# A change to a kernel

A Trainium2 kernel in raw Bass. Each change is traced through the code before it is run; then its result is given, and at the end why.

## The inputs

From the reference program:

~~~python
D_MODEL = 1024
BATCH = 1
SEQ = 512
DEPTH = 1
D_PLE = 256
HEAD_DIM = 64
ROPE_DIM = HEAD_DIM // 4
ROPE_THETA = 500000.0
N_HEADS_A = 8
N_HEADS_B = 8
WIDTH_A = N_HEADS_A * HEAD_DIM
WIDTH_B = N_HEADS_B * HEAD_DIM
N_IDX_HEADS = 8
IDX_DIM = 64
TOPK_MAX = 256
Q_BLOCK = 128
EPS = 1e-6
NEG = -1e30
SPLITS = (WIDTH_A, HEAD_DIM, HEAD_DIM, WIDTH_A,
          N_IDX_HEADS * IDX_DIM, IDX_DIM, N_IDX_HEADS,
          WIDTH_B, WIDTH_B, WIDTH_B, N_HEADS_B, WIDTH_B)
D_IN = sum(SPLITS)
DEPTH_2 = 2
GRID_W = 64
CTX_LEN = 256
D_MIX = D_MODEL
BRANCH_W = D_MIX // 2
A_HEADS = 8
A_QK = BRANCH_W // (2 * A_HEADS)
A_V = 2 * A_QK
CONV_W = 3
C_HEADS = 8
C_HEAD_DIM = BRANCH_W // C_HEADS
NA_KH = 8
NA_KW = 16
D_GROUPS = 8
D_GROUP_W = BRANCH_W // D_GROUPS
ROPE_BASE = 10000.0
N_EVEN = (DEPTH_2 + 1) // 2
N_ODD = DEPTH_2 // 2
EVEN_IN = 8 * BRANCH_W
ODD_IN = 6 * BRANCH_W
_drawn_inputs = setup_inputs
def setup_inputs(seed=0):
    out = dict(first_inputs(seed))
    for name, value in second_inputs(seed + 1).items():
        if name != "x":
            out[name + "_2"] = value
    return out
def setup_inputs(seed=0):
    import zlib
    import numpy as np
    out = dict(_drawn_inputs(seed))
    spreads = {}
    factors = {'g_post': 13.034,
     'g_ple': 17.108,
     'lam_a_2': 64.0,
     'subln_a_2': 34.301,
     'rpb_c_2': 38.17,
     'b_mod_2': 7.485,
     'norm_pre_2': 2.787,
     'norm_post_2': 3.896}
    for name, (base, spread) in spreads.items():
        noise = np.random.default_rng([zlib.crc32(name.encode()), seed]).standard_normal(out[name].shape)
        drawn = base * np.exp(spread * noise) if base else spread * noise
        out[name] = __import__('jax').numpy.asarray(drawn.astype(out[name].dtype))
    for name, factor in factors.items():
        out[name] = (out[name] * factor).astype(out[name].dtype)
    return out
~~~

## The kernel

This version passes the check below. Parts that the changes do not touch are left out, as marked.

~~~python
from contextlib import ExitStack
import numpy as np
import concourse.bass as bass
from concourse import mybir
F32 = mybir.dt.float32
F32R = mybir.dt.float32r
ALU = mybir.AluOpType
ACT = mybir.ActivationFunctionType
AX = mybir.AxisListType
P = 128
S = 512
L = 256
D = 1024
NK = D // P
ST = S // P
LT = L // P
HEADS = 8
TOPK = S // 4
EPS = 1e-6
NEG = -1e30
# ... lines 21 to 35 left out
GUEST = {host: mod for host, mod in zip(HOSTS, MODS)}
# ... lines 37 to 46 left out
COL = {}
# ... lines 48 to 57 left out
    ident = np.eye(P)
# ... lines 59 to 90 left out
def lay_out(a):
# ... lines 92 to 143 left out
    bias = np.full((HEADS, 2, 64, 14, 64), NEG, f)
# ... lines 145 to 158 left out
class Attention:
    def __init__(self, tiles, keys, maps, wide):
        self.tiles, self.keys, self.maps, self.wide = tiles, keys, maps, wide
        self.duos = [(pair, t) for pair in range(HEADS // 2) for t in range(tiles)]
        self.steps = 2 * len(self.duos)
    def tile(self, i):
        return self.duos[i // 2][1]
    def next_preps(self, i):
        pair, at = divmod(i, 2 * self.tiles)
        at -= 2 * self.tiles - 2 if self.maps == 2 else 2
        return (pair + 1, at) if at in (0, 1) and pair + 1 < HEADS // 2 else None
def build(nc, dram, out):
    with ExitStack() as ctx:
        def sb(name, shape, dt=F32):
            return ctx.enter_context(nc.sbuf_tensor(name, shape, dt))
        def sem(name):
            return ctx.enter_context(nc.semaphore(name))
        XH, XL = (sb(n, [P, NK, S], F32R) for n in ("x_high", "x_low"))
        CH, CL = (sb(n, [P, NK, L], F32R) for n in ("ctx_high", "ctx_low"))
        BH, BL = (sb(n, [P, 4, S], F32R) for n in ("b_high", "b_low"))
        KH, KL = (sb(n, [P, 4, S + L], F32R) for n in ("k_high", "k_low"))
        QM = sb("q_masked", [P, 4, 2, S], F32R)
        CT = sb("decay", [HEADS, 2, S], F32R)
        MASKR = sb("mask_r", [P, 2, P], F32R)
        WH, WL = (sb(n, [P, ROOM, 512], F32R) for n in ("w_high", "w_low"))
        RAW = sb("w_raw", [P, 2, 4, 512])
        MX = sb("mod_x", [P, NK, 4], F32R)
        SQC = sb("squares_sb", [P, len(SQ), P])
        TAB = sb("tables_sb", [P, 2, S])
        COLS = sb("cols_sb", [P, N_COLS])
        SEL = sb("sel_sb", [4, 2 + 2 * P])
        SM = sb("small", [P, 96])
        MC = sb("mod_cols", [P, 2, 16, 2])
        MROW, GROW = (sb(n, [4, 2, 512]) for n in ("mod_rows", "gate_rows"))
        LAM = sb("lam_sb", [P, 4 * 32])
        AR_COLS = 12352
        AR = sb("arena", [P, AR_COLS])
        CHA, CLA = (t[:, :, :].rearrange("p (a two) n -> p a (two n)", two=2) for t in (CH, CL))
        def arena(at, *shape):
            n = int(np.prod(shape))
            assert at + n <= AR_COLS, (at, shape)
            v = AR[:, at:at + n]
            if len(shape) == 2:
                v = v.rearrange("p (a b) -> p a b", a=shape[0])
            if len(shape) == 3:
                v = v.rearrange("p (a b c) -> p a b c", a=shape[0], b=shape[1])
            return v
        PS = ctx.enter_context(nc.psum_tensor("psum", [P, 8 * 512], F32))
        BANK = [PS[:, 512 * b:512 * b + 512] for b in range(8)]
        square = lambda name: SQC[:, SQ[name], :]
        col = lambda name, k=0: COLS[:, COL[name][0] + k:COL[name][0] + k + 1]
        ident = square("ident")
# ... lines 211 to 215 left out
        def sig(name):
            if name not in named:
                named[name] = sem(name)
            return named[name]
        def tile_in(t):
            return sig(f"x_in{t}" if t < ST else f"ctx_in{t - ST}")
        before, begun = {}, {}
        def stage(kind, name, n):
            if (kind, name) not in begun:
                begun[kind, name] = before.get(kind, 0)
# ... lines 226 to 231 stand in the diff
            eng.wait_ge(bank_full[b], n + 1)
            return BANK[b]
        def consumed(eng, key):
            b, n = fills[key]
            eng.wait_ge(bank_free[b], n + 1)
        def frees(ins, key):
            ins.then_inc(bank_free[fills[key][0]], 1)
# ... lines 239 to 273 left out
        A_X = arena(0, ST, D)
# ... lines 275 to 280 left out
        A_WI = arena(7712, 4, 8)
        A_QI = arena(7744, 4, S)
        A_SCW = arena(7744, 3, S)
        A_SC = arena(9792, 3, S)
        A_R = arena(11328, 2, S)
        A_KF = arena(3328, 2, S)
# ... lines 287 to 297 left out
        M_O = arena(0, ST, D)
        M_X = arena(4096, ST, D)
        M_PIN = arena(8192, ST, 256)
# ... lines 301 to 309 stand in the diff
        E_QCP = arena(2048, 2, S)
        E_V = arena(3072, LT + ST, 512)
        E_KF = arena(6144, 4, S)
        E_R = arena(8192, 2, S)
        E_P = arena(6144, 4, S + L)
        E_PT = arena(9216, 4, S + L)
# ... lines 316 to 321 left out
        pair = lambda t: t.rearrange("p (a n) -> p a n", a=2)
        E_ROW = arena(3072, 2, D)
        E_BROW, E_NROW = arena(9216, D), arena(10240, D)
        E_O = arena(6144, ST + LT, D)
        E_X = arena(0, 3, D)
# ... lines 327 to 336 left out
        N_ROW = arena(2048, D)
        N_BROW, N_NROW = arena(4096, D), arena(5120, D)
        N_O = arena(8192, ST, D)
        N_X = arena(3072, 3, D)
        gate_row = lambda layer, i: (MROW if layer else GROW)[:, i % 2, :]
        PAIR_BIAS = lambda h: N_B[:, h % 2, :]
# ... lines 343 to 345 left out
        def _(pe):
# ... lines 347 to 360 left out
            def next_bank(key):
                turn[0] += 1
                return open_bank(key, (turn[0] - 1) % 8)
            def fills_bank(mm, key):
                mm.then_inc(bank_full[fills[key][0]], 1)
            used, tied = [0], {}
            by_k = lambda hi, lo, n: [(hi[:, k, :], lo[:, k, :]) for k in range(n)]
            X, C, B, CA, MXS = (by_k(*p) for p in ((XH, XL, NK), (CH, CL, NK), (BH, BL, 4), (CHA, CLA, 4), (MX, MX, NK)))
            split = lambda name: lambda k: pe.wait_ge(sig(name), k + 1)
            turned = lambda name: lambda k: consumed(pe, (name, k))
            due = []
            def unit(chunk, k, x, c=None):
# ... lines 373 to 377 left out
                for i, (kind, j, a, b) in enumerate(spec):
                    key = (chunk, i)
                    acc = next_bank(key) if k == 0 else BANK[fills[key][0]]
                    hi, lo = (c if kind.endswith("c") else x)[k]
# ... lines 382 to 398 left out
                    for n, (l, r) in enumerate(passes):
                        mm = pe.matmul(o, l, r, start=(k == 0 and n == 0 and kind != "fc"),
# ... lines 401 to 403 left out
                if k < len(units) - 1:
                    used[0] += 1
                    mm.then_inc(w_used, 1)
# ... lines 407 to 410 left out
            def turn_due():
                while due:
                    layer, i = due.pop()
                    consumed(pe, (f"mod{layer}_{i}", 0))
                    acc = next_bank(("modT", layer, i))
                    for j in range(4):
                        mm = pe.matmul(acc[:, 2 * j:2 * j + 2], MROW[:, i % 2, P * j:P * j + P], SEL[:, 0:2],
                                       start=True, stop=True)
                    fills_bank(mm, ("modT", layer, i))
            def gemm(chunk, x, c=None, ready=None):
                n = len(UNITS[chunk])
                for k in range(n):
                    if ready:
                        ready(k)
                    unit(chunk, k, x, c)
                    if chunk in GUEST:
                        unit("mod%d_%d" % GUEST[chunk], k, MXS)
                    if k == min(3, n - 2):
                        turn_due()
                if chunk in GUEST and GUEST[chunk][1] < 4:
                    due.append(GUEST[chunk])
            def turns(name, tiles, src, n_k):
# ... lines 433 to 440 stand in the diff
                    acc = next_bank((name, i))
                    fills_bank(pe.matmul(acc[:, :], square(perm), q, start=True, stop=True), (name, i))
            def scores(key, bank, prep, t, kh, kl, extra=()):
                pe.wait_ge(sig("qm"), prep + 1)
                qh, ql = (QM[:, slot_of(prep), n, P * t:P * t + P] for n in range(2))
                n_keys = kh.shape[-1]
                acc = (open_bank if n_keys <= 512 else open_two)(key, bank)
                for c0 in range(0, n_keys, 512):
                    part = slice(c0, min(c0 + 512, n_keys))
                    passes = [(qh, kh[:, part], c0), (ql, kh[:, part], c0), (qh, kl[:, part], c0), *extra]
                    for n, (l, r, c) in enumerate(passes):
                        mm = pe.matmul(acc[:, c:c + r.shape[-1]], l, r, start=n == 0, stop=n == len(passes) - 1)
                fills_bank(mm, key)
                qm_last[prep] = key
            def attention(name, keys_of, v_of, p_of, pt_of, extra=lambda head, t, w: ()):
# ... lines 456 to 462 left out
                def turn(i):
# ... lines 464 to 467 left out
                    for c in range(0, n, 4):
                        key = (name, "T", i, c)
                        acc = open_bank(key, 4 + (i % 2 if a.wide <= 512 else c // 4))
                        for kt in range(c, min(n, c + 4)):
                            mm = pe.transpose(acc[:, P * (kt - c):P * (kt - c) + P],
                                              p_of(i)[:, P * kt:P * kt + P], ident)
                        fills_bank(mm, key)
                def values(i):
# ... lines 476 to 486 left out
                    acc = BANK[fills[key][0]]
                    for kt in range(*((0, middle) if half == 0 else (middle, n))):
                        for hh in range(2):
                            mm = pe.matmul(acc[64 * hh:64 * hh + 64, 0:P], v_of(2 * pr + hh, kt),
# ... lines 491 to 507 left out
                        values(i)
                        score(i + lead, 1)
                turn(a.steps - 1)
                for i in range(a.steps, a.steps + 3):
# ... lines 512 to 518 stand in the diff
            rotate("rope_a", ROPE_A, "perm_a")
            pe.wait_ge(sig("ki_split"), 1)
            for h in range(HEADS):
                for t in range(1, ST):
# ... lines 523 to 537 left out
            def decay(head, t, w):
                one = MASKR[0:HEADS, 0, head:head + 1].broadcast_to((HEADS, P))
# ... lines 540 to 546 left out
            gemm("ma1", X)
            gemm("ba0", CA, ready=split("oa_lo"))
            gemm("ba1", CA)
            gemm("mb0", X)
            gemm("mb1", X)
            gemm("bb0", B, ready=split("ob_lo"))
            gemm("bb1", B)
# ... lines 554 to 565 stand in the diff
                for i in (4, 5):
                    consumed(pe, (f"mod{layer}_{i}", 0))
                    for v in range(2 - layer):
                        key = ("modG", layer, i, v)
# ... lines 570 to 580 stand in the diff
            gemm("e_v", X, C)
            pe.wait_ge(sig("ke_lo"), 4)
            for j in range(2):
                consumed(pe, ("e_k", 4 + j))
            for i in range(ST + LT):
# ... lines 586 to 591 left out
            for i in range(6):
                pe.wait_ge(sig("sq"), i + 1)
                acc = next_bank(("ms", i))
                fills_bank(pe.matmul(acc[:, :], square("ones_blk"), E_SQ[:, i, :], start=True, stop=True),
                           ("ms", i))
            for chunk in ("e_ga", "cb", "ub", "bb", "gc"):
                gemm(chunk, X, C)
            gate_rows(0)
            mixed = [(BH[:, k, :], BL[:, k, :]) for k in range(4)] + X[4:]
# ... lines 601 to 612 stand in the diff
                consumed(pe, ("n_k", i))
            for i in range(ST + LT):
                consumed(pe, ("n_v", i))
            attention("n", keys, lambda head, kt: N_V[:, kt, 64 * head:64 * head + 64],
                      lambda i: N_P[:, i % 3, :], lambda d, hh, kt: N_PT[:, 2 * (d % 2) + hh, P * kt:P * kt + P])
            for chunk in ("gn", "ud", "gd"):
                gemm(chunk, X)
            gemm("dft0", B, ready=turned("ud"))
            gemm("dft1", B)
            for j in range(4):
                for i in range(2):
                    consumed(pe, (f"dft{i}", j))
                acc = next_bank(("fmix", j))
# ... lines 626 to 642 left out
        def _(sp):
# ... lines 644 to 646 left out
            sp.dma_start(COLS[:, :], dram["cols"]).then_inc(sig("consts_in"), 16)
            sp.dma_start(TAB[:, :, :], dram["tables"][0:2].rearrange("a p n -> p a n")).then_inc(sig("consts_in"), 16)
            sp.dma_start(SEL[:, :], dram["sel"]).then_inc(sig("consts_in"), 16)
            sp.dma_start(LAM[:, :], dram["lam"].broadcast_to((P, P))).then_inc(sig("consts_in"), 16)
            for g in range(N_GRANULES):
# ... lines 652 to 654 left out
                sp.dma_start(RAW[:, g % 2, :, :].rearrange("p a n -> p (a n)"),
                             dram["stream"][g]).then_inc(raw_in[g % 2], 16)
        SSQ, NEGMAX, ROWSUM, RINV, TOP8 = 0, 16, 24, 32, 40
        scr = lambda c, n=1: SM[:, c:c + n]
        @block.scalar
        def _(act):
            at = [0]
            def high(upto):
                while at[0] <= min(upto, N_UNITS - 1):
# ... lines 664 to 668 left out
                    act.copy(WH[:, u % ROOM, :], RAW[:, (u // 4) % 2, u % 4, :]).then_inc(w_hi, 1)
                    at[0] += 1
            def ahead(chunk):
                high(UNITS[chunk][-1] + ROOM - 1)
            def link(ins):
                n = act_step[0] = act_step[0] + 1
# ... lines 675 to 687 stand in the diff
                   .then_inc(root_made, 1)
            def guest_rows(host):
                layer, i = GUEST[host]
                key = (f"mod{layer}_{i}", 0)
                ps = filled(act, key)
                if (layer, i) in ((0, 4), (0, 5)):
# ... lines 694 to 701 left out
            def prep(name, head, m, q, mask, width=S):
# ... lines 703 to 705 left out
                act.activation(QM[:, slot_of(p), 0, 0:width], q, ACT.Copy, scale=mask).then_inc(sig("qm_hi"), 1)
# ... lines 707 to 711 left out
            for n in range(2):
                act.copy(MASKR[:, n, :], SQC[:, n, :]).then_inc(sig("mask_r"), 1)
# ... lines 714 to 836 left out
            for half, name in enumerate(("ma", "mb")):
# ... lines 838 to 844 left out
                for c in range(2):
                    ahead(f"{('ba', 'bb')[half]}{c}")
                    if half:
                        for j in range(4 * c, 4 * c + 4):
                            act.wait_ge(sig("mrg"), j + 1)
                            act.copy(XH[:, j, :], M_MG[:, 8 + j, :]).then_inc(sig("mrg_hi"), 1)
            act.wait_ge(sig("mrg_lo"), 8)
            for t in range(ST):
                act.dma_start(M_X[:, t, :], dram["x"][P * t:P * t + P, :]).then_inc(sig(f"x_in{t}"), 16)
            act.dma_start(M_PIN[:, :, :], dram["p"].rearrange("(t p) n -> p t n", p=P)).then_inc(sig("p_in"), 16)
            for r, v in enumerate((M_GPOST, M_GPLE)):
                act.dma_start(v, dram["rows"][r:r + 1, :].broadcast_to((P, D))).then_inc(sig("norm_rows_in"), 16)
# ... lines 857 to 865 left out
                consumed(act, ("wo1", t))
            rms("o", ST, lambda t: M_O[:, t, :], o_ready, M_JUNK)
            for k in range(2):
# ... lines 869 to 874 stand in the diff
                    ps = filled(act, (f"ple{c}", t))
                    frees(act.copy(M_O[:, t, 512 * c:512 * c + 512], ps[:, :]), (f"ple{c}", t))
# ... lines 877 to 883 stand in the diff
                    ps = filled(act, (f"pg{c}", t))
                    if i >= 2:
                        act.wait_ge(sig("ge"), i - 1)
# ... lines 887 to 906 stand in the diff
                ps = filled(act, ("e_q", i))
                q = E_QT[:, i, :] if i < 4 else E_QCP[:, i - 4, :]
                frees(act.activation(q, ps[:, :], ACT.Copy, scale=32 ** -0.5), ("e_q", i))
            ahead("e_k")
            for i in range(6):
# ... lines 912 to 914 left out
                else:
                    p = 2 * (i - 4)
                    act.copy(KH[:, p:p + 2, 0:L], pair(ps)).then_inc(sig("kc_hi"), 1)
# ... lines 918 to 921 left out
            for j in range(4):
                act.wait_ge(sig("rope_e_out"), 5 + j)
                act.copy(KH[:, j, L:L + S], E_KF[:, j, :]).then_inc(sig("ke_hi"), 1)
            def exps_two(name):
                def f(i, t, m):
# ... lines 927 to 931 left out
                    frees(act.activation(E_P[:, 2 * (i % 2) + m, 0:w], PS[:, 512 * b:512 * b + w], ACT.Exp,
                                         bias=scr(NEGMAX + c), accum_out=scr(ROWSUM + c)), key)
# ... lines 934 to 975 left out
            act.dma_start(E_BROW, dram["rows"][4:5, :].broadcast_to((P, D))).then_inc(sig("gate_rows0_in"), 16)
            act.dma_start(E_NROW, dram["rows"][2:3, :].broadcast_to((P, D))).then_inc(sig("gate_rows0_in"), 16)
            act.wait_ge(sig("x2_out"), 16 * ST)
            for t in range(3):
                src = dram["x2"][P * t:P * t + P, :]
                act.dma_start(E_X[:, t, :], src).then_inc(tile_in(t), 16)
            act.wait_ge(sig("row0"), 4)
            ahead("eo0")
            for c in range(2):
                if c:
                    ahead("eo1")
                for t in range(ST + LT - 2 * c):
                    ps = filled(act, (f"eo{c}", t))
                    frees(act.copy(E_O[:, t, 512 * c:512 * c + 512], ps[:, :]), (f"eo{c}", t))
            def e_ready(t):
# ... lines 991 to 1014 stand in the diff
                p = 2 * (i - 4)
                hi, k = (KH[:, i, 0:S], ps) if i < 4 else (KH[:, p:p + 2, S:S + L], pair(ps))
                act.copy(hi, k).then_inc(sig("nk_hi"), 1)
# ... lines 1018 to 1021 left out
            def exps_n(i, t, m):
# ... lines 1023 to 1030 left out
                if t == ST - 1 and i // (2 * ST) + 1 < HEADS // 2:
                    h = 2 * (i // (2 * ST)) + hh
                    act.dma_start(PAIR_BIAS(h), dram["bias"][h + 2]).then_inc(sig(f"bias_in{hh}"), 16)
# ... lines 1034 to 1039 left out
            for j in range(4):
                act.wait_ge(sig("gn_g"), j + 1)
                act.copy(KH[:, j, 0:S], N_QT[:, j, :]).then_inc(sig("nix_hi"), 1)
# ... lines 1043 to 1056 left out
            for j in range(4):
                consumed(act, ("fmix", j))
                act.copy(XH[:, 4 + j, :], N_Y[:, j, :]).then_inc(sig("nix_hi"), 1)
            act.wait_ge(sig("nix_lo"), 8)
            act.dma_start(N_BROW, dram["rows"][5:6, :].broadcast_to((P, D))).then_inc(sig("gate_rows1_in"), 16)
            act.dma_start(N_NROW, dram["rows"][3:4, :].broadcast_to((P, D))).then_inc(sig("gate_rows1_in"), 16)
            act.wait_ge(sig("row1"), 2)
            for t in range(3):
                act.dma_start(N_X[:, t, :], dram["x3"][P * t:P * t + P, :]).then_inc(sig(f"x_in{t}"), 16)
            act.dma_start(N_QT[:, 0:2, :].rearrange("p a n -> p (a n)"), dram["x3"][P * 3:P * 4, :]).then_inc(sig("x_in3"), 16)
# ... lines 1067 to 1075 left out
            for t in range(ST):
                act.wait_ge(sig("x4"), t + 1)
                act.dma_start(out[P * t:P * t + P, :], N_O[:, t, :]).then_inc(sig("stored"), 16)
            act.wait_ge(sig("stored"), 16 * ST)
        @block.vector
        def _(dve):
            dve_step = [0]
            def link(ins):
# ... lines 1084 to 1093 stand in the diff
                qm = QM[:, slot_of(p), :, 0:width]
                dve.scalar_tensor_tensor(qm[:, 1, :], q, mask, qm[:, 0, :].bitcast(F32), ALU.mult,
                                         ALU.subtract).then_inc(sig("qm"), 1)
            def low(out, x, hi, hi_name, n):
                dve.wait_ge(sig(hi_name), n)
                return dve.tensor_tensor(out, x, hi.bitcast(F32), ALU.subtract)
            rms("x", ST)
            for t in range(ST):
                dve.wait_ge(sig(f"x_in{t}"), 16)
                dve.tensor_scalar(A_X[:, t, :], A_X[:, t, :], scr(SSQ + t), None, ALU.mult).then_inc(sig("xn"), 1)
# ... lines 1104 to 1134 left out
            for i, (q, src) in enumerate(ROPE_A):
# ... lines 1136 to 1139 left out
                if i == 1:
                    for n in range(2):
                        dve.wait_ge(sig("rope_a_out"), n + 1)
                        ins = low(BL[:, n, :], A_KF[:, n, :], BH[:, n, :], "ki_hi", n + 1)
# ... lines 1144 to 1151 left out
            for h in range(HEADS):
                if h + 1 < HEADS:
                    prep_i(h + 1)
                for t in range(1, ST):
                    i, w = 3 * h + t - 1, P * (t + 1)
                    consumed(dve, ("i", i))
                    r, acc = A_R[:, i % 2, 0:w], A_SC[:, t - 1, 0:w]
                    if h == 0:
                        ins = dve.tensor_scalar(acc, r, A_WI[:, t, h:h + 1], None, ALU.mult)
                    else:
                        dve.wait_ge(sig("idx_sum"), i - 2)
                        ins = dve.scalar_tensor_tensor(acc, r, A_WI[:, t, h:h + 1], acc, ALU.mult, ALU.add)
                    ins.then_inc(sig("idx_sum"), 1)
            def topk(t):
# ... lines 1166 to 1168 left out
                src = sc
                for _ in range(TOPK // 8):
                    link(dve.max(best, src))
                    link(dve.match_replace(work, best, src, TAKEN))
                    src = work
# ... lines 1174 to 1277 left out
            for c, name, q, hi, lo in (("ga", "oa", A_QA, CHA, CLA), ("gb", "ob", A_QB, BH, BL)):
# ... lines 1279 to 1285 left out
                for j in range(4):
                    dve.wait_ge(sig(f"{name}_g"), j + 1)
                    low(lo[:, j, :], q[:, j, :], hi[:, j, :], f"{name}_hi", j + 1).then_inc(sig(f"{name}_lo"), 1)
            modulation(0, (0, 1, 2))
            for half, name in enumerate(("ba", "bb")):
                for j in range(8):
# ... lines 1292 to 1298 left out
                    if half:
                        consumed(dve, key)
                        dve.tensor_tensor(g, g, M_MG[:, j, :], ALU.add).then_inc(sig("mrg"), 1)
                        dve.wait_ge(sig("mrg"), j + 1)
                        low(XL[:, j, :], g, XH[:, j, :], "mrg_hi", j + 1).then_inc(sig("mrg_lo"), 1)
            modulation(1, (0,))
# ... lines 1305 to 1318 stand in the diff
            modulation(1, (1,))
# ... lines 1320 to 1327 stand in the diff
                    consumed(dve, (f"pg{c}", t))
# ... lines 1329 to 1361 stand in the diff
                frees(low(KL[:, p, 0:L], pair(ps), KH[:, p, 0:L], "kc_hi", i + 1), ("e_k", 4 + i))
            dve.wait_ge(sig("tab_e_in"), 16)
            for i, (q, src) in enumerate(ROPE_E):
                consumed(dve, src)
# ... lines 1366 to 1368 left out
            for j in range(4):
                dve.wait_ge(sig("rope_e_out"), 5 + j)
                low(KL[:, j, L:L + S], E_KF[:, j, :], KH[:, j, L:L + S], "ke_hi", j + 1).then_inc(sig("ke_lo"), 1)
# ... lines 1372 to 1449 left out
            low_mixed([(XH[:, 4 + j, :], XL[:, 4 + j, :], E_Y[:, j, :]) for j in range(4)],
                      [(CH[:, 4 + 2 * p:6 + 2 * p, :], CL[:, 4 + 2 * p:6 + 2 * p, :], pair(E_YCP[:, p, :])) for p in range(2)], 6)
            dve.wait_ge(sig("mix_lo"), 12)
            dve.wait_ge(sig("gate_rows0_in"), 32)
            modulation(0, (4, 5), (lambda v: E_ROW[:, v, :], E_BROW, E_NROW))
# ... lines 1455 to 1478 stand in the diff
                part = (slice(None), i, slice(0, S)) if i < 4 else (slice(None), p, slice(S, S + L))
                frees(low(KL[part], ps if i < 4 else pair(ps), KH[part], "nk_hi", i + 1), ("n_k", i))
            for t in range(LT):
                ps = filled(dve, ("n_v", ST + t))
                frees(dve.tensor_copy(N_V[:, ST + t, :], ps[:, :]), ("n_v", ST + t))
            def max_n(i, t, m):
# ... lines 1485 to 1491 left out
                bias = PAIR_BIAS(hh)[:, 64 * (6 - 2 * t):64 * (14 - 2 * t)]
# ... lines 1493 to 1508 left out
            for j in range(4):
                low(KL[:, j, 0:S], N_QT[:, j, :], KH[:, j, 0:S], "nix_hi", j + 1).then_inc(sig("nix_lo"), 1)
# ... lines 1511 to 1521 left out
            for j in range(4):
                consumed(dve, ("fmix", j))
                low(XL[:, 4 + j, :], N_Y[:, j, :], XH[:, 4 + j, :], "nix_hi", 5 + j).then_inc(sig("nix_lo"), 1)
            dve.wait_ge(sig("gate_rows1_in"), 32)
            modulation(1, (4, 5), (lambda v: N_ROW, N_BROW, N_NROW))
# ... lines 1527 to 1540 stand in the diff
    from concourse.bass_utils import run_bass_kernel_spmd
    nc = bacc.Bacc("TRN2", target_bir_lowering=False, num_devices=1)
    arrays = lay_out(inputs)
    dram = {n: nc.dram_tensor(n, arrays[n].shape, F32, kind="ExternalInput").ap() for n in INPUTS}
    for n in ("x2", "x3"):
        dram[n] = nc.dram_tensor(n + "_kept", (S, D), F32, kind="Internal").ap()
# ... lines 1547 to 1550 left out
~~~

## The check

Each version is built for the chip and then run in the instruction-level simulator with its race detector on. The run must end, and the outputs must be finite and agree with the reference within bounds. A version can fail by a data race, a semaphore race, a deadlock, NaN or inf, wrong values, a read of memory that it has not written, or a refusal by the build. The simulator fills memory that was never written with NaN and refuses most reads of bytes that still belong to an earlier tile.

## Change 1, to the kernel above

~~~diff
--- before.py
+++ after.py
@@ -226,6 +226,7 @@
                 before[kind] = begun[kind, name] + n
             return sig(kind), begun[kind, name]
         fills, count, turn = {}, [0] * 8, [0]
+        globals()["FILLS"] = fills
         unit_done = {}
         def filled(eng, key):
             b, n = fills[key]
@@ -301,9 +302,12 @@
         M_TMP = arena(8192, 2, S)
         M_GPOST = arena(9216 + 1024, D)
         M_GPLE = arena(10240 + 1024, D)
-        M_JUNK = TAB[:, :, :].rearrange("p a n -> p (a n)")
+        M_JUNK = QM[:, 0, :, :].rearrange("p a n -> p (a n)")
+        G_TC = TAB[:, :, :]
         G_XN = arena(0, ST, D)
-        G_CX = arena(10240, LT, D)
+        G_CX = arena(9216, LT, D)
+        G_X3N = [arena(c, D) for c in (3072, 4096, 5120, 0)]
+        rows_of = lambda tiles: [tiles[:, t, :] for t in range(tiles.shape[1])]
         G_T = arena(8192, 4, S)
         E_QT = arena(0, 4, S)
         E_QC = arena(2048, 4, L)
@@ -433,8 +437,16 @@
                 for k in range(n_k):
                     acc = next_bank((name, k))
                     for t in range(tiles):
-                        mm = pe.transpose(acc[:, P * t:P * t + P], src[:, t, P * k:P * k + P], ident)
+                        mm = pe.transpose(acc[:, P * t:P * t + P], src[t][:, P * k:P * k + P], ident)
                     fills_bank(mm, (name, k))
+            def turn_pairs(name, src):
+                for p in range(NK // 2):
+                    acc = next_bank((name, p))
+                    for k in range(2):
+                        for t in range(LT):
+                            c = L * k + P * t
+                            mm = pe.transpose(acc[:, c:c + P], src[:, t, P * (2 * p + k):P * (2 * p + k) + P], ident)
+                    fills_bank(mm, (name, p))
             def rotate(name, tiles, perm):
                 for i, (q, src) in enumerate(tiles):
                     consumed(pe, src)
@@ -512,7 +524,7 @@
                     values(i)
             pe.wait_ge(sig("consts_in"), 16 * 5)
             pe.wait_ge(sig("xn"), ST)
-            turns("xT", ST, A_X, NK)
+            turns("xT", ST, rows_of(A_X), NK)
             gemm("keys", X, ready=turned("xT"))
             gemm("qi", X)
             gemm("qa", X)
@@ -554,12 +566,14 @@
             gemm("wo0", X, ready=split("mrg_lo"))
             gemm("wo1", X)
             pe.wait_ge(sig("p_in"), 16)
-            turns("pT", ST, M_PIN, 2)
+            turns("pT", ST, rows_of(M_PIN), 2)
             gemm("ple0", B, ready=turned("pT"))
             gemm("ple1", B)
             pe.wait_ge(sig("x1"), ST)
-            turns("x1T", ST, M_X, NK)
+            turns("x1T", ST, rows_of(M_X), NK)
             gemm("pg0", X, ready=turned("x1T"))
+            pe.wait_ge(sig("cn"), LT)
+            turn_pairs("cT", G_CX)
             gemm("pg1", X)
             turn_due()
             def gate_rows(layer):
@@ -570,11 +584,9 @@
                         acc = next_bank(key)
                         fills_bank(pe.matmul(acc[:, :], SEL[:, 2 + P * v:2 + P * v + P], gate_row(layer, i),
                                              start=True, stop=True), key)
-            pe.wait_ge(sig("cn"), LT)
-            turns("cT", LT, G_CX, NK)
             pe.wait_ge(sig("x2n"), ST)
-            turns("x2T", ST, G_XN, NK)
-            pe.wait_ge(sig("cT_lo"), NK)
+            turns("x2T", ST, rows_of(G_XN), NK)
+            pe.wait_ge(sig("cT_lo"), NK // 2)
             gemm("e_q", X, C, ready=split("x2T_lo"))
             gemm("e_k", X, C)
             rotate("rope_e", ROPE_E, "perm_e")
@@ -601,12 +613,12 @@
             mixed_c = [(KH[:, k, 0:L], KL[:, k, 0:L]) for k in range(4)] + C[4:]
             gemm("eo0", mixed, mixed_c, ready=lambda k: pe.wait_ge(sig("mix_lo"), 3 * (k // 2) + 3))
             gemm("eo1", mixed, mixed_c)
+            pe.wait_ge(sig("x3n"), ST)
+            turns("x3T", ST, G_X3N, NK)
+            gemm("n_q", X, ready=split("x3T_lo"))
             pe.wait_ge(sig("c3n"), LT)
-            turns("c3T", LT, E_O[:, ST:, :], NK)
-            pe.wait_ge(sig("x3n"), ST)
-            turns("x3T", ST, G_XN, NK)
-            pe.wait_ge(sig("c3T_lo"), NK)
-            gemm("n_q", X, ready=split("x3T_lo"))
+            turn_pairs("c3T", E_O[:, ST:, :])
+            pe.wait_ge(sig("c3T_lo"), NK // 2)
             gemm("n_k", X, C)
             gemm("n_v", X, C)
             for i in range(6):
@@ -675,13 +687,20 @@
                 ins.then_inc(sig("act_step"), 1)
                 act.wait_ge(sig("act_step"), n)
             act_step = [0]
-            def rms(name, n, src, ready, junk, c=SSQ, width=D):
+            def rms(name, n, src, ready, junk, c=SSQ, width=D, each=False):
                 squares_summed, b = stage("squares_summed", name, n)
                 for t in range(n):
                     ready(t)
                     if b + t:
                         act.wait_ge(squares_summed, b + t)
                     act.activation(junk, src(t), ACT.Square, accum_out=scr(c + t)).then_inc(squares_summed, 1)
+                    if each:
+                        root_made, r = stage("root_made", name, n)
+                        act.wait_ge(squares_summed, b + t + 1)
+                        act.activation(scr(c + t), scr(c + t), ACT.Sqrt, bias=col("eps"), scale=1.0 / width)\
+                           .then_inc(root_made, 1)
+                if each:
+                    return
                 act.wait_ge(squares_summed, b + n)
                 root_made, b = stage("root_made", name, 1)
                 act.activation(scr(c, n), scr(c, n), ACT.Sqrt, bias=col("eps"), scale=1.0 / width)\
@@ -869,6 +888,8 @@
                 ps = filled(act, ("pT", k))
                 act.copy(BH[:, k, :], ps[:, :]).then_inc(sig("pT_hi"), 1)
             act.wait_ge(sig("x1"), ST)
+            for t in range(LT):
+                act.dma_start(G_CX[:, t, :], dram["ctx"][P * t:P * t + P, :]).then_inc(sig(f"ctx_in{t}"), 16)
             for c in range(2):
                 ahead(f"ple{c}")
                 for t in range(ST):
@@ -877,7 +898,14 @@
             for k in range(NK):
                 ps = filled(act, ("x1T", k))
                 act.copy(XH[:, k, :], ps[:, :]).then_inc(sig("x1T_hi"), 1)
+            rms("cx", LT, lambda t: G_CX[:, t, :], lambda t: act.wait_ge(sig(f"ctx_in{t}"), 16), M_JUNK, c=8)
+            def affine_pairs(name):
+                for p in range(NK // 2):
+                    consumed(act, (name, p))
+                    act.copy(CH[:, 2 * p:2 * p + 2, :], pair(G_TC[:, p % 2, :])).then_inc(sig(f"{name}_hi"), 1)
             for c in range(2):
+                if c:
+                    affine_pairs("cT")
                 ahead(f"pg{c}")
                 for t in range(ST):
                     i = 4 * c + t
@@ -887,20 +915,15 @@
                     frees(act.activation(M_TMP[:, i % 2, :], ps[:, :], ACT.Sigmoid), (f"pg{c}", t))
                 guest_rows(f"pg{c}")
             rms("e", ST, lambda t: M_O[:, t, :], lambda t: act.wait_ge(sig("ge"), 5 + t), M_JUNK)
-            act.wait_ge(sig("x2"), ST)
+            def affine_split(name):
+                for k in range(NK):
+                    consumed(act, (name, k))
+                    act.copy(XH[:, k, :], G_T[:, k % 4, :]).then_inc(sig(f"{name}_hi"), 1)
+            rms("x2", ST, lambda t: M_X[:, t, :], lambda t: act.wait_ge(sig("x2"), t + 1), M_JUNK, each=True)
             for t in range(ST):
                 act.dma_start(dram["x2"][P * t:P * t + P, :], M_X[:, t, :]).then_inc(sig("x2_out"), 16)
-            for t in range(LT):
-                act.dma_start(G_CX[:, t, :], dram["ctx"][P * t:P * t + P, :]).then_inc(sig(f"ctx_in{t}"), 16)
-            def affine_split(name, n_k, hi):
-                for k in range(n_k):
-                    consumed(act, (name, k))
-                    act.copy(hi[:, k, :], G_T[:, k % 4, 0:hi.shape[-1]]).then_inc(sig(f"{name}_hi"), 1)
-            rms("x2", ST, lambda t: M_X[:, t, :], lambda t: None, M_JUNK)
-            rms("cx", LT, lambda t: G_CX[:, t, :], lambda t: act.wait_ge(sig(f"ctx_in{t}"), 16), M_JUNK, c=8)
             act.dma_start(TAB[:, :, :], dram["tables"][2:4].rearrange("a p n -> p a n")).then_inc(sig("tab_e_in"), 16)
-            affine_split("cT", NK, CH)
-            affine_split("x2T", NK, XH)
+            affine_split("x2T")
             act.wait_ge(sig("x2_out"), 16 * ST)
             ahead("e_q")
             for i in range(6):
@@ -991,24 +1014,24 @@
                 consumed(act, ("eo0", t))
                 consumed(act, ("eo1", t))
             rms("eo", ST + LT, lambda t: E_O[:, t, :], e_ready, M_JUNK, c=0)
-            for t in range(3, ST + LT):
-                act.wait_ge(sig("x3"), t - 2)
-                src = dram["x2"][P * t:P * t + P, :] if t < ST else dram["ctx"][P * (t - ST):P * (t - ST) + P, :]
-                act.dma_start(E_X[:, t % 3, :], src).then_inc(tile_in(t), 16)
-            act.wait_ge(sig("x3"), ST)
+            def x3_ready(t):
+                act.wait_ge(sig("x3"), t + 1)
+                n = t + 3
+                if n < ST + LT:
+                    src = dram["x2"][P * n:P * n + P, :] if n < ST else dram["ctx"][P * (n - ST):P * (n - ST) + P, :]
+                    act.dma_start(E_X[:, n % 3, :], src).then_inc(tile_in(n), 16)
+            rms("x3", ST + LT, lambda t: E_O[:, t, :], x3_ready, M_JUNK, c=0, each=True)
             for t in range(ST):
                 act.dma_start(dram["x3"][P * t:P * t + P, :], E_O[:, t, :]).then_inc(sig("x3_out"), 16)
-            act.wait_ge(sig("x3"), ST + LT)
-            rms("x3", ST + LT, lambda t: E_O[:, t, :], lambda t: None, M_JUNK, c=0)
             act.wait_ge(sig("x3_out"), 16 * ST)
-            affine_split("c3T", NK, CH)
-            affine_split("x3T", NK, XH)
+            affine_split("x3T")
             for h in range(2):
                 act.dma_start(PAIR_BIAS(h), dram["bias"][h]).then_inc(sig(f"bias_in{h}"), 16)
             ahead("n_q")
             for i in range(4):
                 ps = filled(act, ("n_q", i))
                 frees(act.activation(N_QT[:, i, :], ps[:, :], ACT.Copy, scale=0.125), ("n_q", i))
+            affine_pairs("c3T")
             ahead("n_k")
             for i in range(6):
                 ps = filled(act, ("n_k", i))
@@ -1084,10 +1107,25 @@
                 dve_step[0] += 1
                 ins.then_inc(sig("dve_step"), 1)
                 dve.wait_ge(sig("dve_step"), dve_step[0])
+            def root_of(name, n, t, c=SSQ):
+                root_made, b = stage("root_made", name, n)
+                dve.wait_ge(root_made, b + t + 1)
+                link(dve.reciprocal(scr(c + t), scr(c + t)))
             def rms(name, n, c=SSQ, width=D):
                 root_made, b = stage("root_made", name, 1)
                 dve.wait_ge(root_made, b + 1)
                 link(dve.reciprocal(scr(c, n), scr(c, n)))
+            weighed = [0]
+            def weigh(name, n, tile, gain):
+                squares_summed, b = stage("squares_summed", name, n)
+                for t in range(n):
+                    dve.wait_ge(squares_summed, b + t + 1)
+                    dve.tensor_tensor(tile(t), tile(t), gain(t), ALU.mult).then_inc(sig("weighed"), 1)
+                weighed[0] += n
+            def add_normed(t, o, x, out, name, c=SSQ):
+                if t == 0:
+                    dve.wait_ge(sig("weighed"), weighed[0])
+                dve.scalar_tensor_tensor(out, o, scr(c + t), x, ALU.mult, ALU.add).then_inc(sig(name), 1)
             def prep(name, head, m, q, mask, width=S):
                 p = prep_of(name, head, m)
                 dve.wait_ge(sig("qm_hi"), p + 1)
@@ -1305,14 +1343,12 @@
             for t in range(ST):
                 ps = filled(dve, ("wo1", t))
                 frees(dve.tensor_copy(M_O[:, t, 512:1024], ps[:, :]), ("wo1", t))
+            dve.wait_ge(sig("norm_rows_in"), 32)
+            weigh("o", ST, lambda t: M_O[:, t, :], lambda t: M_GPOST)
             rms("o", ST)
-            dve.wait_ge(sig("norm_rows_in"), 32)
-            def add_normed(t, o, x, g, name, c=SSQ):
-                link(dve.scalar_tensor_tensor(o, o, scr(c + t), g, ALU.mult, ALU.mult))
-                dve.tensor_tensor(x, x, o, ALU.add).then_inc(sig(name), 1)
             for t in range(ST):
                 dve.wait_ge(sig(f"x_in{t}"), 32)
-                add_normed(t, M_O[:, t, :], M_X[:, t, :], M_GPOST, "x1")
+                add_normed(t, M_O[:, t, :], M_X[:, t, :], M_X[:, t, :], "x1")
             for k in range(2):
                 ps = filled(dve, ("pT", k))
                 frees(low(BL[:, k, :], ps[:, :], BH[:, k, :], "pT_hi", k + 1), ("pT", k))
@@ -1320,8 +1356,29 @@
             for k in range(NK):
                 ps = filled(dve, ("x1T", k))
                 frees(low(XL[:, k, :], ps[:, :], XH[:, k, :], "x1T_hi", k + 1), ("x1T", k))
+            rms("cx", LT, c=8)
+            for t in range(LT):
+                dve.tensor_scalar(G_CX[:, t, :], G_CX[:, t, :], scr(8 + t), None, ALU.mult).then_inc(sig("cn"), 1)
+            def affine_pairs(name, layer):
+                def low_part(p):
+                    t = slice(2 * p, 2 * p + 2)
+                    low(CL[:, t, :], pair(G_TC[:, p % 2, :]), CH[:, t, :], f"{name}_hi", p + 1)\
+                        .then_inc(sig(f"{name}_lo"), 1)
+                for p in range(NK // 2):
+                    ps = filled(dve, (name, p))
+                    if p >= 2:
+                        dve.wait_ge(sig(f"{name}_lo"), p - 1)
+                    for n in range(2):
+                        k, c = 2 * p + n, slice(L * n, L * n + L)
+                        ins = dve.tensor_scalar(G_TC[:, p % 2, c], ps[:, c], MC[:, layer, 8 + k, 1:2],
+                                                MC[:, layer, k, 1:2], ALU.mult, ALU.add)
+                    frees(ins, (name, p))
+                    if p:
+                        low_part(p - 1)
+                low_part(NK // 2 - 1)
             for c in range(2):
                 if c:
+                    affine_pairs("cT", 0)
                     modulation(1, (2,))
                 for t in range(ST):
                     consumed(dve, (f"ple{c}", t))
@@ -1329,33 +1386,33 @@
                     e = M_O[:, t, 512 * c:512 * c + 512]
                     dve.tensor_tensor(e, e, M_TMP[:, t % 2, :], ALU.mult).then_inc(sig("ge"), 1)
             modulation(1, (3,))
+            weigh("e", ST, lambda t: M_O[:, t, :], lambda t: M_GPLE)
             rms("e", ST)
-            dve.wait_ge(sig("norm_rows_in"), 32)
-            for t in range(ST):
-                add_normed(t, M_O[:, t, :], M_X[:, t, :], M_GPLE, "x2")
-            def affine_split(name, layer, v, n_k, hi, lo):
-                w = hi.shape[-1]
+            def normed_out(name, n, tiles, n_x, signal, place, c=SSQ):
+                def one(t):
+                    root_of(name, n, t, c)
+                    dve.tensor_scalar(place(t), tiles(t), scr(c + t), None, ALU.mult)\
+                       .then_inc(sig(signal if t < n_x else "c3n"), 1)
+                return one
+            x2_normed = normed_out("x2", ST, lambda t: M_X[:, t, :], ST, "x2n", lambda t: G_XN[:, t, :])
+            for t in range(ST):
+                add_normed(t, M_O[:, t, :], M_X[:, t, :], M_X[:, t, :], "x2")
+                if t:
+                    x2_normed(t - 1)
+            x2_normed(ST - 1)
+            def affine_split(name, layer):
                 def low_part(k):
-                    low(lo[:, k, :], G_T[:, k % 4, 0:w], hi[:, k, :], f"{name}_hi", k + 1)\
-                        .then_inc(sig(f"{name}_lo"), 1)
-                for k in range(n_k):
+                    low(XL[:, k, :], G_T[:, k % 4, :], XH[:, k, :], f"{name}_hi", k + 1).then_inc(sig(f"{name}_lo"), 1)
+                for k in range(NK):
                     ps = filled(dve, (name, k))
                     if k >= 4:
                         dve.wait_ge(sig(f"{name}_lo"), k - 3)
-                    frees(dve.tensor_scalar(G_T[:, k % 4, 0:w], ps[:, 0:w], MC[:, layer, 8 + k, v:v + 1], MC[:, layer, k, v:v + 1],
+                    frees(dve.tensor_scalar(G_T[:, k % 4, :], ps[:, :], MC[:, layer, 8 + k, 0:1], MC[:, layer, k, 0:1],
                                             ALU.mult, ALU.add), (name, k))
                     if k:
                         low_part(k - 1)
-                low_part(n_k - 1)
-            rms("x2", ST)
-            for t in range(ST):
-                dve.tensor_scalar(G_XN[:, t, :], M_X[:, t, :], scr(SSQ + t), None, ALU.mult).then_inc(sig("x2n"), 1)
-            rms("cx", LT, c=8)
-            for t in range(LT):
-                dve.tensor_scalar(G_CX[:, t, :], G_CX[:, t, :], scr(8 + t), None, ALU.mult).then_inc(sig("cn"), 1)
-            affine_split("cT", 0, 1, NK, CH, CL)
-            dve.wait_ge(sig("cT_lo"), NK)
-            affine_split("x2T", 0, 0, NK, XH, XL)
+                low_part(NK - 1)
+            affine_split("x2T", 0)
             for i in range(2):
                 ps = filled(dve, ("e_k", 4 + i))
                 p = slice(2 * i, 2 * i + 2)
@@ -1455,24 +1512,20 @@
             for t in range(ST + LT - 2, ST + LT):
                 ps = filled(dve, ("eo1", t))
                 frees(dve.tensor_copy(E_O[:, t, 512:1024], ps[:, :]), ("eo1", t))
+            dve.wait_ge(sig("row0"), 4)
+            weigh("eo", ST + LT, lambda t: E_O[:, t, :], lambda t: E_ROW[:, t // ST, :])
             rms("eo", ST + LT, c=0)
-            dve.wait_ge(sig("row0"), 4)
+            x3_normed = normed_out("x3", ST + LT, lambda t: E_O[:, t, :], ST, "x3n",
+                                   lambda t: G_X3N[t] if t < ST else E_O[:, t, :], c=0)
             for t in range(ST + LT):
-                o = E_O[:, t, :]
                 dve.wait_ge(tile_in(t), 48 if t < ST else 32)
-                link(dve.scalar_tensor_tensor(o, o, scr(t), E_ROW[:, t // ST, :], ALU.mult, ALU.mult))
-                dve.tensor_tensor(o, o, E_X[:, t % 3, :], ALU.add).then_inc(sig("x3"), 1)
-            rms("x3", ST + LT, c=0)
-            dve.wait_ge(sig("x3"), ST + LT)
-            for t in range(ST):
-                dve.tensor_scalar(G_XN[:, t, :], E_O[:, t, :], scr(t), None, ALU.mult).then_inc(sig("x3n"), 1)
-            for t in range(LT):
-                o = E_O[:, ST + t, :]
-                dve.tensor_scalar(o, o, scr(ST + t), None, ALU.mult).then_inc(sig("c3n"), 1)
+                add_normed(t, E_O[:, t, :], E_X[:, t % 3, :], E_O[:, t, :], "x3")
+                if t:
+                    x3_normed(t - 1)
+            x3_normed(ST + LT - 1)
             dve.wait_ge(sig("x3_out"), 16 * ST)
-            affine_split("c3T", 1, 1, NK, CH, CL)
-            dve.wait_ge(sig("c3T_lo"), NK)
-            affine_split("x3T", 1, 0, NK, XH, XL)
+            affine_split("x3T", 1)
+            affine_pairs("c3T", 1)
             for i in range(6):
                 ps = filled(dve, ("n_k", i))
                 p = slice(2 * (i - 4), 2 * (i - 4) + 2)
@@ -1527,14 +1580,13 @@
             for t in range(ST):
                 ps = filled(dve, ("oo1", t))
                 frees(dve.tensor_copy(N_O[:, t, 512:1024], ps[:, :]), ("oo1", t))
+            dve.wait_ge(sig("row1"), 2)
+            weigh("oo", ST, lambda t: N_O[:, t, :], lambda t: N_ROW)
             rms("oo", ST)
-            dve.wait_ge(sig("row1"), 2)
-            for t in range(ST):
-                o = N_O[:, t, :]
+            for t in range(ST):
                 x = N_X[:, t, :] if t < 3 else N_QT[:, 0:2, :].rearrange("p a n -> p (a n)")
                 dve.wait_ge(sig(f"x_in{t}"), 64)
-                link(dve.scalar_tensor_tensor(o, o, scr(t), N_ROW, ALU.mult, ALU.mult))
-                dve.tensor_tensor(o, o, x, ALU.add).then_inc(sig("x4"), 1)
+                add_normed(t, N_O[:, t, :], x, N_O[:, t, :], "x4")
 INPUTS = ("stream", "x", "ctx", "p", "cols", "rows", "squares", "tables", "sel", "lam", "bias")
 def kernel(**inputs):
     import concourse.bacc as bacc
~~~

### Trace

1. Hunks in order.
 - `FILLS`: a global alias of `fills`.
 - Layout: `M_JUNK` moves from `TAB` to `QM` slot 0; `G_TC` is `TAB`; `G_CX` moves to columns 9216..11264; `G_X3N` is at 3072, 4096, 5120 and 0.
 - PE: `turns` takes a list of rows; `turn_pairs` puts two ctx k-tiles in one bank; cT moves between pg0 and pg1, and c3T moves after n_q.
 - ACT: `rms(each=True)` makes one root per row; the ctx load moves up; `affine_pairs` is new; `affine_split` is X only; x3 loads go inside `x3_ready`.
 - DVE: `root_of`, `weigh`, a one-instruction `add_normed`, `affine_pairs`, `normed_out`. Semaphores: `weighed`, `squares_summed`, `root_made`, `cn`, `cT_*`, `c3T_*`, `x2n`, `x3n`.

2. Junk in `QM`. Is a live query overwritten? `QM[:, 0, :, :]` is 2 x 512 = 1024 columns, the width of a squared row. rms "o" waits `consumed(act, ("wo1", t))`; wo1 follows all earlier scores on PE, and PE matmuls complete in order. rms "eo" waits for eo1, after the e scores. Later preps write on ACT after `act.wait_ge(squares_summed, b + t + 1)` or `b + n`, so the junk has landed. DVE writes `qm[:, 1, :]` only after `qm_hi`. The output becomes F32R, a 4-byte type that ACT already writes with `act.copy(XH...)`. Closed.

3. Stage numbering. ACT's block is written before DVE's, so bases follow ACT order: x, o, cx, e, x2, and later eo, x3, oo. For x2, `stage("root_made", name, n)` has n = 4 on ACT and 4 in `root_of`; for x3 both have 6. DVE meets the names in the same order. `weigh` reads the squares_summed base with the same n. Counts agree.

4. Ctx load. G_CX[1] (10240..11264) covers `M_GPOST`. GPOST is read only by `weigh("o")`, and `add_normed` at t=0 waits `sig("weighed")` >= 4 before x1. ACT issues the loads after `act.wait_ge(sig("x1"), ST)`. M_PIN and M_TMP end at 9216, and M_GPLE starts at 11264. `ctx_in` reaches 16 here and 32 for the later E_X load, matching DVE's 32. Closed.

5. cT chain. DVE multiplies G_CX by `scr(8 + t)` after the linked reciprocal; `cn` reaches 2; PE transposes. In `turn_pairs`, c is 0, 128, 256, 384: k-tile 2p is at 0..255 and 2p+1 at 256..511. DVE uses `c = slice(L * n, L * n + L)` and MC index 2p+n with v = 1. `pair` gives [P, 2, 256], fitting `CH[:, 2p:2p+2, :]`. Values match the old per-k form.
 Slot reuse: at p=2, `cT_lo` >= 1, so slot 0 was read by DVE, and by ACT before it through `cT_hi`. At p=3, `cT_lo` >= 2. Only the second `tensor_scalar` increments; ACT's copy also reads the first half. The Trainium skill's PSUM page says the VectorE queue is strict FIFO, so the second's completion covers the first. Closed.

6. Is MC ready for layer 0 parts 2 and 3 at the earlier cT? `modulation(0, (0, 1, 2))` precedes; part 3 is in left-out lines. Every line from 1305 down to the old cT use is printed and has none, so part 3 lies before 1305, ahead of the new place.

7. `TAB` reload. `act.dma_start(TAB...)` follows rms x2, which waits for x2 = 4. DVE's `low_part(3)` read of TAB precedes ge, weigh and x2 on the FIFO. ACT's copies were seen through `cT_hi` = 4 before those DVE steps. Closed.

8. Deadlock around pg1. `ahead("pg1")` may stall on PE. ACT does `affine_pairs("cT")` first; it needs DVE's cT, which needs PE's `turn_pairs` after pg0, and pg0's weights come from `ahead("pg0")`. DVE reaches cT after the c=0 ge steps, fed by ACT's pg0 sigmoids. `guest_rows("pg0")` is before cT on ACT, so `turn_due` in pg1 is satisfied. `modulation(1, (2,))` after cT frees any modT bank that pg1 later opens. No cycle.

9. x2 rows. ACT waits `x2` >= t+1, then overwrites scr(t), already read by add t. DVE goes add 0, add 1, normed 0 (root 1), add 2, normed 1, add 3, normed 2, normed 3. `G_XN[t]` is M_O[t], last read by add t. M_X is not changed while it is stored. `x2n` reaches 4. G_T[2..3] lies on G_CX[0], whose cT transposes DVE has already drained. Closed.

10. `weigh` algebra. Squares are taken on the unweighted o; the multiply waits `squares_summed` b+t+1. Then o·g·(1/rms)+x is the old value. For e, M_O is complete at ge = 5+t before the square. The cumulative counts 4, 8, 14, 18 all belong to DVE. `E_ROW` is waited through `row0` 4.

11. x3 rows. `x3_ready(0)` loads row 3 into slot 0 after add 0; rows 4 and 5 follow add 1 and add 2. Add 3 waits 48, which the load issued at t=0 gives. No cycle. `G_X3N[0]` and `[1]` lie on E_ROW, dead after `weighed`; `[3]` lies on E_X slot 0, written after add 4 while the slot's last reader is add 3, with no load n=6. `[2]` at 5120 lies on old E_V space; attention, and after it subln and the convolution, ended before eo. Rows 4 and 5 are normalised in place after their squares. x3 stores read E_O 0..3, which stay until `x3_out` = 64, waited by DVE before G_T (8192..10240) is written. c3 rows at 10240..12288 are outside G_T.

12. c3T after n_q. Does anything written in between cover 10240..12288? ACT issues `PAIR_BIAS` loads before c3T is transposed, and N_QT copies that may come before it. N_QT copies wait for n_q, but PE's c3T comes after n_q, so its place matters as does N_B's; both definitions are left out. Printed lines use `N_QT[:, 0:2]` beside N_O (8192..12288), N_X and N_ROW, which puts those two rows clear of the c3 rows. N_B's place is not visible and no printed line puts it on them. CH is free, because eo1 is consumed; TAB is dead after rope_e. ACT order is x3T, n_q, c3T, and PE's is the same; n_k waits `c3T_lo` = 4. No cycle.

13. Final oo: weigh after squares, then add into N_O; each x4 store waits `x4`. Operands of the new stt are SBUF, start partition 0, with a [P,1] scalar. Closed.

14. No printed line yields a fault. The riskiest new access is x3n row 3 over E_X slot 0, closed by the wait in `root_of`, since ACT makes root 3 only after add 3; the remaining doubt is the unseen N_B place against the c3 rows. The forecast is a pass.

Verdict before the run: it passes the check (chance of passing: 77 in 100).

### Result

The version passed the check.

## Why change 1 passed

A near version deadlocked:

~~~text
DeadlockException: Deadlock detected!
simulate(): machine quiescent with 18 timeline(s) still parked — deadlock:
  core 0 I-10397: parked on SemWait { wait: SyncWait { sync_type: semaphore, id: 118, ant_name: Some("w_hi"), wait_mode: sem_ge_imm, wait_value: Some(312), wait_reg: None }, receive_overhead_ns: 35 }
  core 0 I-10832: parked on SemWait { wait: SyncWait { sync_type: semaphore, id: 118, ant_name: Some("w_hi"), wait_mode: sem_ge_imm, wait_value: Some(312), wait_reg: None }, receive_overhead_ns: 0 }
[cut]
~~~

From that version to this one (the hunks that bear on the fault; 5 others are left out):

~~~diff
--- before.py
+++ after.py
@@ -307,4 +307,6 @@
         G_XN = arena(0, ST, D)
         G_CX = arena(9216, LT, D)
+        G_X3N = [arena(c, D) for c in (3072, 4096, 5120, 0)]
+        rows_of = lambda tiles: [tiles[:, t, :] for t in range(tiles.shape[1])]
         G_T = arena(8192, 4, S)
         E_QT = arena(0, 4, S)
@@ -1013,9 +1015,11 @@
                 consumed(act, ("eo1", t))
             rms("eo", ST + LT, lambda t: E_O[:, t, :], e_ready, M_JUNK, c=0)
-            for t in range(3, ST + LT):
-                act.wait_ge(sig("x3"), t - 2)
-                src = dram["x2"][P * t:P * t + P, :] if t < ST else dram["ctx"][P * (t - ST):P * (t - ST) + P, :]
-                act.dma_start(E_X[:, t % 3, :], src).then_inc(tile_in(t), 16)
-            rms("x3", ST + LT, lambda t: E_O[:, t, :], lambda t: act.wait_ge(sig("x3"), t + 1), M_JUNK, c=0, each=True)
+            def x3_ready(t):
+                act.wait_ge(sig("x3"), t + 1)
+                n = t + 3
+                if n < ST + LT:
+                    src = dram["x2"][P * n:P * n + P, :] if n < ST else dram["ctx"][P * (n - ST):P * (n - ST) + P, :]
+                    act.dma_start(E_X[:, n % 3, :], src).then_inc(tile_in(n), 16)
+            rms("x3", ST + LT, lambda t: E_O[:, t, :], x3_ready, M_JUNK, c=0, each=True)
             for t in range(ST):
                 act.dma_start(dram["x3"][P * t:P * t + P, :], E_O[:, t, :]).then_inc(sig("x3_out"), 16)
@@ -1513,5 +1517,5 @@
             rms("eo", ST + LT, c=0)
             x3_normed = normed_out("x3", ST + LT, lambda t: E_O[:, t, :], ST, "x3n",
-                                   lambda t: G_XN[:, t, :] if t < ST else E_O[:, t, :], c=0)
+                                   lambda t: G_X3N[t] if t < ST else E_O[:, t, :], c=0)
             for t in range(ST + LT):
                 dve.wait_ge(tile_in(t), 48 if t < ST else 32)
~~~

The easiest place to break is the handshake over `x3`. DVE runs add 0, add 1, then `x3_normed(0)`, which waits in `root_of` for ACT's first x3 root; add 2 comes only after it, so `x3` stands at 2 there. In this version `x3_ready(t)` waits only `act.wait_ge(sig("x3"), t + 1)`, loads row t+3, and the square and root of row t follow. Root 0 therefore needs `x3` of 1, which add 0 gives.

The near version ran all three loads first, under `act.wait_ge(sig("x3"), t - 2)`: 1, 2, then 3. ACT stuck at 3, before any x3 root; DVE stuck on root 0, before add 2. That closes the cycle. The printed parks on `w_hi` >= 312 are likely downstream: ACT alone raises `w_hi`, and its `ahead("n_q")` lies behind the stuck wait. The parks on `x3` and `root_made` are not printed.

Placement matters as well. Row 0 in `G_XN` would lie on `E_X` slot 0, where row 3 is loaded for add 3; with interleaved loads those two could clash (not run). `G_X3N` puts row 0 at 3072 and only row 3 at 0, written after add 4. The rule, that a producer must not wait, ahead of its result, for a count its consumer raises only after that result, comes from the code.

On a chip. No chip run of this version is shown, and a pass in the simulator leaves that open.

The trace in hindsight. Step 11 decided it: loads issued row by row, and `G_X3N[3]` on slot 0 written after add 4. Its "No cycle" tests the load that add 3 needs; the dependence of `x3_normed(0)` on ACT's root is walked only for x2, in step 9, so the real deadlock risk is closed in part. Step 14 names the slot overlay as riskiest and does not single out the `x3_ready` interleaving. The recounted numbers agree: 4, 8, 14, 18 for `weighed`, 9216 as the end of `M_PIN` and `M_TMP`, 48 and 32 for the loads. Steps 6, 8 and 12 rest partly on left-out lines (layer-0 modulation, the hosts, the places of `N_B` and `N_QT`); the pass settles these doubts for the simulator only.

To carry over. When a per-row result replaces a batched one between two engines, walk both queues and check that no prefetch loop ahead of the first result waits for a count that the other engine raises only after receiving it. Check also that the earlier-written rows do not land on a buffer still being refilled.
